# A change to a kernel

A Trainium2 kernel in raw Bass. Each change is traced through the code before it is run; then its result is given, and at the end why.

## The inputs

From the reference program:

~~~python
D_MODEL = 1024
BATCH = 1
SEQ = 512
DEPTH = 2
GDN_HEADS = 4
GDN_DK = 128
GDN_DV = 128
GDN_CONV = 4
GDN_CHUNK = 64
RWKV_HEADS = 8
RWKV_N = 64
RWKV_DECAY_LORA = 64
RWKV_AAA_LORA = 64
RWKV_GATE_LORA = 128
RWKV_LN_EPS = 64e-5
NSA_HEADS = 16
NSA_GROUPS = 2
NSA_HD = 64
CMP_LEN = 32
CMP_STRIDE = 16
CMP_HIDDEN = 256
SEL_BLOCK = 64
SEL_TOPN = 16
WINDOW = 512
NSA_QBLOCK = 64
ROPE_THETA = 500000.0
ROPE_DIM = NSA_HD // 4
D_FF = 4 * D_MODEL
NORM_EPS = 1e-6
GDN_QK_W = GDN_HEADS * GDN_DK
GDN_V_W = GDN_HEADS * GDN_DV
GDN_CONV_W = 2 * GDN_QK_W + GDN_V_W
GDN_W = GDN_CONV_W + GDN_V_W + 2 * GDN_HEADS
RWKV_W = RWKV_HEADS * RWKV_N
RWKV_IN_W = 3 * RWKV_W + RWKV_DECAY_LORA + RWKV_AAA_LORA + RWKV_GATE_LORA
AB_IN_W = GDN_W + RWKV_IN_W
AB_OUT_W = GDN_V_W + RWKV_W
NSA_KV_W = NSA_GROUPS * NSA_HD
NSA_IN_W = NSA_HEADS * NSA_HD + 6 * NSA_KV_W + 3 * NSA_HEADS
NSA_OUT_W = NSA_HEADS * NSA_HD
N_EVEN = (DEPTH + 1) // 2
N_ODD = DEPTH // 2
~~~

The reference program's inputs, by name, type and shape:

~~~text
x: float32 [1, 512, 1024]
positions: int32 [1, 512]
norm_mix_pre: float32 [2, 1024]
norm_mix_post: float32 [2, 1024]
norm_ffn_pre: float32 [2, 1024]
norm_ffn_post: float32 [2, 1024]
w_ffn_up: float32 [2, 1024, 4096]
w_ffn_down: float32 [2, 4096, 1024]
ab_w_in: float32 [1, 1024, 3848]
ab_w_out: float32 [1, 1024, 1024]
gdn_conv: float32 [1, 4, 1536]
gdn_a_log: float32 [1, 4]
gdn_dt_bias: float32 [1, 4]
gdn_norm: float32 [1, 128]
rwkv_mu: float32 [1, 1792]
rwkv_w0: float32 [1, 512]
rwkv_w2: float32 [1, 64, 512]
rwkv_a0: float32 [1, 512]
rwkv_a2: float32 [1, 64, 512]
rwkv_g2: float32 [1, 128, 512]
rwkv_k_k: float32 [1, 512]
rwkv_k_a: float32 [1, 512]
rwkv_r_k: float32 [1, 8, 64]
rwkv_ln_w: float32 [1, 512]
rwkv_ln_b: float32 [1, 512]
nsa_w_in: float32 [1, 1024, 1840]
nsa_w_out: float32 [1, 1024, 1024]
nsa_pe_k: float32 [1, 32, 64]
nsa_w1_k: float32 [1, 2048, 256]
nsa_w2_k: float32 [1, 256, 64]
nsa_pe_v: float32 [1, 32, 64]
nsa_w1_v: float32 [1, 2048, 256]
nsa_w2_v: float32 [1, 256, 64]
~~~

## The kernel

This version passes the check below. Parts that the changes do not touch are left out, as marked.

~~~python
from contextlib import ExitStack
import numpy as np
import concourse.bass as bass
from concourse import mybir
F32 = mybir.dt.float32
F32R = mybir.dt.float32r
I32 = mybir.dt.int32
ALU = mybir.AluOpType
ACT = mybir.ActivationFunctionType
AX = mybir.AxisListType
P = 128
T = 512
NT = T // P
D = 1024
# ... lines 15 to 17 left out
RING = 4
GH, RH = 4, 8
# ... lines 20 to 26 left out
HALF = 8
LEVELS = 7
C_IN0 = 0
# ... lines 30 to 37 left out
def columns(parts):
    at, off = 0, {}
    for name, n in parts:
# ... lines 41 to 54 stand in the diff
        lo, hi = C_OFF[name]
        c[:, lo:hi] = np.asarray(a, np.float32).reshape(P, hi - lo)
    r, q = np.arange(P)[:, None], np.arange(P)[None, :]
    put("ident", r == q)
    put("ones", np.ones((P, P)))
    put("strict", r < q)
    put("incl", r <= q)
    put("bones", (r // 64) == (q // 64))
    half = (r < 64).astype(np.float32)
    cum = np.concatenate([(r < q) - half, (r <= q) - half], 1) * -np.exp(np.float32(-0.5))
# ... lines 65 to 81 left out
        self.e, self.sem, self.base, self.n = eng, sem, 0, 0
    def link(self, ins):
        ins.then_inc(self.sem, 1)
        self.n += 1
        self.e.wait_ge(self.sem, self.base + self.n)
    def sig(self, ins, sem, value):
        ins.then_inc(sem, 1)
        self.e.wait_ge(sem, value)
# ... lines 90 to 97 left out
def program(nc, wstream, x, pos, params, consts, rows, out):
    with ExitStack() as ctx:
        sems = {}
        def sem(name):
            if name not in sems:
                sems[name] = ctx.enter_context(nc.semaphore(name))
            return sems[name]
        def sb(name, shape, dt=F32, c=ctx):
            return c.enter_context(nc.sbuf_tensor(name, shape, dt))
        bank = [ctx.enter_context(nc.psum_tensor(f"bank{i}", [P, 512], F32)) for i in range(8)]
        ring = sb("ring", [P, RING, D])
        con = sb("con", [P, C_N])
        par = sb("par", [P, P_N])
        xres = sb("xres", [P, NT, D])
# ... lines 112 to 115 left out
        rowbuf = sb("rowbuf", [P, D])
        spare = sb("spare", [P, 1])
        spare_act = sb("spare_act", [P, 1])
        st = sb("st", [P, 32])
        def C(name):
            return con[:, C_OFF[name][0]:C_OFF[name][1]]
        def PR(name):
            return par[:, P_OFF[name][0]:P_OFF[name][1]]
        ident, ones, incl, bones = C("ident"), C("ones"), C("incl"), C("bones")
        eps = C("eps")[:, 0:1]
        ln_eps = C("eps")[:, 1:2]
        x_d = x.rearrange("(i p) d -> p i d", p=P)
# ... lines 128 to 139 left out
        gst = sb("gst", [P, 4, 16], c=l0)
        gs = sb("gs", [P, NT, 7, GH], c=l0)
        QB, KB, VB, RB, KRB, VRB, WA, GD = 0, 4, 8, 12, 16, 20, 24, 25
# ... lines 143 to 149 stand in the diff
        tmpc = sb("tmpc", [P, 2, T], c=l0p)
        l0p.close()
# ... lines 152 to 199 left out
        slot_sems = [sem(f"w_loaded{s}") for s in range(RING)]
        def slot(c):
            return ring[:, c % RING, :]
        def stored(c):
            b = SLOT[c] if c < NTB else None
            if b is None or b >= 24:
# ... lines 206 to 213 stand in the diff
                sp.dma_start(slot(c), wstream[bass.ds(it * RING + (base + RING + c), 1)].rearrange("a p d -> (a p) d")).then_inc(slot_sems[c], 16)
            for c in range(RING, C_OUT0):
                sp.wait_ge(sem("w_lo"), c - RING + 1)
                sp.dma_start(slot(c), wstream[stored(c)]).then_inc(slot_sems[c % RING], 16)
            sp.wait_ge(sem("yr_ready"), NT)
            with sp.Fori(0, N_CHUNK // RING - 1 - first) as it:
                for c in range(RING):
                    refill(it, c, first * RING)
        def split_hi(a, dn, c, it=0, per=0):
            a.e.wait_ge(slot_sems[c % RING], it * (16 * per // RING) + 16 * (c // RING + 1))
            a.e.wait_ge(sem("w_used"), it * per + c + 1)
            a.sig(a.e.activation(dn[2][:, c % RING, :], slot(c), ACT.Copy), sem("w_hi"), it * per + c + 1)
        def used(eng, c, it=0, per=0):
            eng.wait_ge(sem("w_used"), it * per + (c + 1 + RING))
        def split_lo(v, dn, c, it=0, per=0):
            v.e.wait_ge(sem("w_hi"), it * per + c + 1)
            v.sig(v.e.tensor_tensor(dn[3][:, c % RING, :], slot(c), dn[2][:, c % RING, :].bitcast(F32), ALU.subtract), sem("w_lo"), it * per + c + 1)
        def weights(pe, c, it=0, per=0):
            pe.wait_ge(sem("w_lo"), it * per + c + 1)
        def mm3(pe, out, lh, ll, rh, rl, start, stop):
            pe.matmul(out, lh, rh, start=start, stop=False)
            pe.matmul(out, lh, rl, start=False, stop=False)
            return pe.matmul(out, ll, rh, start=False, stop=stop)
        NORM_TURN = (0, 2, 3, 5)
        def norm_pe(pe, c, ut):
            if c == 2:
                pe.wait_ge(sem("right_out"), 12)
            elif c % 2:
# ... lines 242 to 248 stand in the diff
                ins.then_inc(sem("turned"), 1)
        def turned(dn, i, h):
            v = (slice(None), slice(4 * h, 4 * h + 4), slice(i * P, (i + 1) * P))
# ... lines 252 to 258 stand in the diff
            for i in range(NT):
# ... lines 260 to 266 stand in the diff
                if i >= 1:
                    high(i - 1)
            high(NT - 1)
        def norm_dve(v, c, dn, ut, row):
            def low(i):
                for h in range(2):
                    hi, lo, src = turned(dn, i, h)
                    v.e.wait_ge(sem("high_done"), 8 * NORM_TURN[c] + 2 * i + h + 1)
                    v.link(v.e.tensor_tensor(lo, src, hi.bitcast(F32), ALU.subtract))
            v.e.wait_ge(sem("pre_loaded"), 16 * (c + 1))
            for i in range(NT):
# ... lines 278 to 284 stand in the diff
        def pre_in(act, c, row):
            act.dma_start(row[:, :], rows[5 + c:6 + c, :].to_broadcast([P, D])).then_inc(sem("pre_loaded"), 16)
        def post_act(a, c, ready, scratch):
            for i in range(NT):
# ... lines 289 to 291 left out
                a.link(a.e.activation(scratch(i), ffo[:, i, :], ACT.Square, accum_out=st[:, 16 + i:17 + i]))
# ... lines 293 to 311 left out
        rk = xres[:, 0:2, :].rearrange("p a (b t) -> p (a b) t", b=2)
        sq = xres[:, 2, :].rearrange("p (b t) -> p b t", b=2)
        tmpd = xres[:, 3, :].rearrange("p (b t) -> p b t", b=2)
        LW_BANK = (5, 6, 7, 4)
        Z_BANK = (3, 0, 1, 2)
        def F(b):
# ... lines 318 to 326 stand in the diff
                              start=True, stop=True).then_inc(sem("a_ready"), 1)
            def w_lora():
                pe.wait_ge(sem("wd_tanh"), 1)
                for i in range(NT):
                    if i == 0:
                        pe.wait_ge(sem("a_done"), 4)
                    pe.matmul(bank[LW_BANK[i]][:, :], fT[0:64, WA, PAD + i * P:PAD + (i + 1) * P], PR("w2a2")[0:64, :],
                              start=True, stop=True).then_inc(sem("lw_ready"), 1)
            def turn_ba():
                pe.wait_ge(sem("lw_in"), 4)
                for i in range(NT):
# ... lines 338 to 346 stand in the diff
                pe.matmul(bank[6 if j < 4 else 7][0:8, :], window, sq[:, j % 2, :], start=(j in (0, 4)), stop=(j in (3, 11))).then_inc(sem("ss_ready"), 1)
            def spread_norm(j):
                if j in (0, 4):
                    pe.wait_ge(sem("inv_norm"), 1 if j == 0 else 2)
# ... lines 351 to 357 stand in the diff
                    pe.wait_ge(sem("normed"), 4)
                    pe.wait_ge(sem("bonus_sb"), 1)
# ... lines 360 to 410 left out
        def pass_over(pe, c):
            pe.wait_ge(slot_sems[c % RING], 16 * (c // RING + 1))
# ... lines 413 to 415 left out
        def proj0_dve(v):
            e = v.e
            def shift(p):
                j, b = MIXED.index(p), SLOT[p]
                e.wait_ge(sem("diff"), j + 1)
                v.sig(e.scalar_tensor_tensor(F(b), tmpd[:, j % 2, :], PR("mu")[:, b - RB:b - RB + 1], F(b), ALU.mult, ALU.add), sem("shifted"), j + 1)
            def conv(b):
# ... lines 423 to 428 left out
                for i in range(1, 4):
                    ins = e.scalar_tensor_tensor(acc, tap(b, i), cw(i), acc, ALU.mult, ALU.add)
                    v.link(ins) if i < 3 else ins.then_inc(sem("conv_done"), 1)
            def log_decay():
                for i in range(NT):
                    e.wait_ge(sem("lw_ready"), i + 1)
                    e.tensor_tensor(lws[:, i, :], bank[LW_BANK[i]][:, :], PR("w0"), ALU.add).then_inc(sem("lw_in"), 1)
            def gates_in():
                e.wait_ge(sem("zba_ready"), 1)
# ... lines 438 to 460 stand in the diff
                e.wait_ge(sem("sq_done"), b + 1)
                v.link(e.tensor_scalar(rk[:, b, :], aT[:, b, :], -1.0, PR("k_a")[:, b:b + 1], ALU.add, ALU.mult))
                v.link(e.scalar_tensor_tensor(F(KRB + b), rk[:, b, :], 1.0, F(KRB + b), ALU.add, ALU.mult))
            def receptance(b):
                e.scalar_tensor_tensor(rk[:, b, :], F(RB + b), PR("r_k")[:, b:b + 1], F(KRB + b), ALU.mult, ALU.mult).then_inc(sem("rk_done"), 1)
            def inverse(n):
                e.wait_ge(sem("root"), n)
                e.reciprocal(nr[:, :], nr[:, :]).then_inc(sem("nr_done"), 1)
            def inverse_lo(n):
                e.wait_ge(sem("nr_hi"), n)
                e.tensor_tensor(nrl[:, :], nr[:, :], nrh[:, :].bitcast(F32), ALU.subtract).then_inc(sem("inv_norm"), 1)
            def normed(j):
                e.wait_ge(sem("spread"), j + 1)
                n = bank[5 + j % 2 if j < 4 else 4 + j % 4][:, :]
                if j < 4:
                    v.sig(e.tensor_tensor(kkT[:, j, :], kkT[:, j, :], n, ALU.mult), sem("normed"), j + 1)
                    e.scalar_tensor_tensor(aT[:, j, :], kkT[:, j, :], -1.0, aT[:, j, :], ALU.mult, ALU.mult)
                elif j < 8:
                    e.scalar_tensor_tensor(F(j - 4), F(j - 4), float(P) ** -0.5, n, ALU.mult, ALU.mult).then_inc(sem("normed"), 1)
                else:
# ... lines 481 to 486 stand in the diff
                    shift(p - 1)
                if p == 6:
                    gates_in()
# ... lines 490 to 494 left out
                if p == 10:
                    gate_sums()
# ... lines 497 to 503 stand in the diff
                if p == 13:
                    inverse_lo(1)
# ... lines 506 to 522 left out
        def proj0_pool(g):
            e = g.e
            e.tensor_copy(spread[:, 0:4, :].rearrange("p b (h c) -> p (b h) c", h=2), ident[:, 0:8].unsqueeze(2).to_broadcast([P, 8, 64]))
            e.tensor_copy(spread[:, 4:12, :], ident[:, 0:8].unsqueeze(2).to_broadcast([P, 8, P])).then_inc(sem("by_pool"), 1)
            for j, p in enumerate(MIXED):
# ... lines 528 to 531 left out
                e.tensor_tensor(tmpd[:, j % 2, :], fT[:, b, PAD - 1:PAD - 1 + T], F(b), ALU.subtract).then_inc(sem("diff"), 1)
        def proj0_act(a):
            e = a.e
            def square(j, src):
                if j >= 2:
                    e.wait_ge(sem("ss_ready"), j - 1)
                e.activation(sq[:, j % 2, :], src, ACT.Square).then_inc(sem("sq_done"), 1)
            def key_norm(b):
                e.wait_ge(sem("shifted"), MIXED.index(KK0 + b) + 1)
                a.link(e.activation(kkT[:, b, :], F(KRB + b), ACT.Copy, scale=PR("k_k")[:, b:b + 1]))
                square(b, kkT[:, b, :])
            def a_gate():
                for b in range(4):
                    e.wait_ge(sem("a_ready"), b + 1)
                    e.activation(aT[:, b, :], bank[4 + b][:, :], ACT.Sigmoid, bias=PR("a0")[:, b:b + 1]).then_inc(sem("a_done"), 1)
            def log_decay():
                for i in range(NT):
# ... lines 549 to 565 stand in the diff
                    e.wait_ge(sem("inv_norm"), 1)
                e.activation(nr[:, :], bank[6 if n == 1 else 7][0:8, :], ACT.Sqrt, bias=eps[0:8]).then_inc(sem("root"), 1)
            def root_hi(n):
# ... lines 569 to 571 left out
                e.activation(nrh[:, :], nr[:, :], ACT.Copy).then_inc(sem("nr_hi"), 1)
# ... lines 573 to 575 left out
            for p in range(NTB):
# ... lines 577 to 604 left out
                if SLOT[p] is None:
                    e.activation(baT[:, :], bank[p % 4][0:8, :], ACT.Copy).then_inc(sem("fT_in"), 1)
                else:
                    e.activation(F(SLOT[p]), bank[p % 4][:, :], ACT.Copy).then_inc(sem("fT_in"), 1)
# ... lines 609 to 632 left out
        def chunk_pool(g):
            e = g.e
            e.memset(Sr[:, :, :], 0.0).then_inc(sem("state_init"), 1)
            def gates(n):
                if n:
                    e.wait_ge(sem("gbc_ready"), n)
                e.tensor_copy(gB[:, :, :], gs[:, n, 0, :].unsqueeze(2).to_broadcast([P, GH, P])).then_inc(sem("gB_in"), 1)
            def decays(n):
                e.wait_ge(sem("d_exp"), n + 1)
                g.link(e.tensor_tensor(Ds[:, n % 2], Dn[:, n % 2], rep4(C("strict")), ALU.mult))
                g.sig(e.tensor_tensor(Dn[:, n % 2], Dn[:, n % 2], rep4(incl), ALU.mult), sem("d_masked"), n + 1)
# ... lines 644 to 878 left out
        def chunk_act(a):
# ... lines 880 to 905 left out
            def turned_vr(n):
                e.wait_ge(sem("pre_turned"), 5 * n + 5)
                e.activation(fT[:, VRB:VRB + 4, tcol(n)], b4(6), ACT.Copy).then_inc(sem("vrt_sb"), 1)
            def level_u(n, lv):
                for g in range(3):
# ... lines 911 to 913 left out
                    e.activation(as_half(dst, lv), src, ACT.Copy).then_inc(sem("tc_sb"), 1)
                for g in range(3):
                    e.wait_ge(sem("u_turned"), X_PER * n + 3 * (lv - 1) + g + 1)
                    e.activation(U[:, 2 * g:2 * g + 2, :], b4(U_BANKS[g])[:, 0:2, :], ACT.Copy).then_inc(sem("u_sb"), 1)
            def turned_t(n):
                for g in range(3):
                    e.wait_ge(sem("tt_turned"), 3 * n + g + 1)
                    e.activation(TT[:, 4 * g:4 * g + 4, :], b4(g), ACT.Copy).then_inc(sem("tt_sb"), 1)
            def recur(m):
# ... lines 923 to 928 left out
                e.activation(Wb[:, :], bank[5][:, :], ACT.Copy).then_inc(sem("w_sb"), 1)
# ... lines 930 to 934 left out
                e.activation(Ub[:, :], bank[7][:, :], ACT.Copy).then_inc(sem("ub_sb"), 1)
# ... lines 936 to 964 left out
        def chunk_dve(v):
# ... lines 966 to 992 left out
            def start_t(n, g):
# ... lines 994 to 996 left out
                e.tensor_tensor(t, t, rep4(ident), ALU.add).then_inc(sem("t_sb"), 1)
# ... lines 998 to 1002 left out
            def level_t(n, lv):
                for g in range(3):
                    e.wait_ge(sem("y_ready"), X_PER * n + 3 * (lv - 1) + g + 1)
                    t = half_of(Ti[:, 2 * g:2 * g + 2].rearrange("p a b c -> p (a b) c"), lv, 0)
                    e.tensor_tensor(t, as_half(bank[g][:, 0:2 * P], lv), t, ALU.add).then_inc(sem("t_sb"), 1)
# ... lines 1008 to 1013 left out
            def recur(m):
# ... lines 1015 to 1025 left out
                if m:
                    e.wait_ge(sem("o1_sb"), m)
                    e.tensor_tensor(o, b4(4), o, ALU.subtract).then_inc(sem("o_done"), 1)
# ... lines 1029 to 1096 left out
        def out0_pool(g):
            e = g.e
            e.wait_ge(sem("aux_loaded"), 16)
            for i in range(NT):
# ... lines 1101 to 1104 left out
                g.sig(e.tensor_tensor(vt, vt, rowbuf[:, 512:1024].rearrange("p (b c) -> p b c", b=4), ALU.add), sem("by_pool"), 1 + i + 1)
# ... lines 1106 to 1110 left out
        def out0_act(a):
            e = a.e
            e.dma_start(rowbuf[:, :], rows[4:5, :].to_broadcast([P, D])).then_inc(sem("aux_loaded"), 16)
            for i in range(NT):
                e.activation(tile4(t2, i), o_of(i), ACT.Square).then_inc(sem("sq_done"), 1)
            a.link(e.activation(z[:, :, :], z[:, :, :], ACT.Silu))
            e.sem_inc(sem("z_silu"), 1)
            for i in range(NT):
                e.wait_ge(sem("normed"), 12 + i + 1)
                e.activation(t1[:, i, :], y_n[:, i, :], ACT.Square).then_inc(sem("sq_done"), 1)
            e.wait_ge(sem("ss_sb"), 1)
# ... lines 1122 to 1128 stand in the diff
        def out0_dve(v):
            e = v.e
            hd = lambda x: x.rearrange("p b (c d) -> p b c d", c=2)
            h8 = lambda k, i: hst[:, k, i, :].rearrange("p (b c) -> p b c", c=2)
            w3 = lambda x: x.unsqueeze(3).to_broadcast([P, 4, 2, 64])
            for i in range(NT):
                y = fT[:, RB:RB + 4, PAD + i * P:PAD + (i + 1) * P]
                v.link(e.tensor_reduce(h8(2, i), hd(y), AX.X, ALU.add))
                v.link(e.tensor_scalar(h8(2, i), h8(2, i), 1.0 / 64, None, ALU.mult))
                v.sig(e.tensor_tensor(hd(tile4(y_n, i)), hd(y), w3(h8(2, i)), ALU.subtract), sem("normed"), 12 + i + 1)
# ... lines 1139 to 1144 left out
            e.wait_ge(sem("root"), 3)
            v.sig(e.reciprocal(hst[:, 1, :, 0:GH], hst[:, 0, :, 0:GH]), sem("inv_norm"), 3)
# ... lines 1147 to 1149 left out
            for i in range(NT):
                yn = tile4(y_n, i)
                v.link(e.tensor_tensor(hd(yn), hd(yn), w3(h8(4, i)), ALU.mult))
                v.link(e.tensor_tensor(y_n[:, i, :], y_n[:, i, :], rowbuf[:, 0:512], ALU.mult))
                e.wait_ge(sem("by_pool"), 1 + i + 1)
                v.link(e.tensor_tensor(yn, yn, v_of(i), ALU.add))
                v.sig(e.tensor_tensor(y_n[:, i, :], bank[4 + i][:, :], y_n[:, i, :], ALU.mult), sem("m_sb"), i + 1)
            for i in range(NT):
                for h in range(2):
                    e.wait_ge(sem("high_done"), 8 + 2 * i + h + 1)
                    hi, lo, src = turned(DM, i, h)
                    v.link(e.scalar_tensor_tensor(lo, src, PR("gnorm") if h == 0 else 1.0, hi.bitcast(F32), ALU.mult, ALU.subtract))
        def out0_pe(pe):
            for i in range(NT):
                ins = pe.matmul(bank[4 + i][:, :], fT[:, GD, PAD + i * P:PAD + (i + 1) * P], PR("g2"), start=True, stop=True)
            ins.then_inc(sem("g_ready"), 1)
            for i in range(NT):
# ... lines 1167 to 1172 left out
                ins.then_inc(sem("turned"), 1)
# ... lines 1174 to 1186 left out
        def row_in(act, r):
            act.dma_start(rowbuf[:, :], rows[r:r + 1, :].to_broadcast([P, D])).then_inc(sem("row_loaded"), 16)
        def oproj_act(a, c, first):
            if c == 0:
                a.e.dma_start(xres[:, :, :], x_d).then_inc(sem("aux_loaded"), 16)
# ... lines 1192 to 1195 left out
            def ready(i):
# ... lines 1197 to 1200 left out
                a.sig(a.e.activation(ffo[:, i, 512:1024], bank[2 * i + 1][:, :], ACT.Copy), sem("ffo_right"), 4 * c + i + 1)
# ... lines 1202 to 1217 left out
        def first_hi(a, dn, c):
            for k in range(2):
                split_hi(a, dn, c + k)
        def first_lo(v, dn, c):
            for k in range(2):
                split_lo(v, dn, c + k)
# ... lines 1224 to 1254 left out
        def mlp_act(a, first, c):
            e, hb = a.e, 2 * HF * c
            for it in range(2):
                for s in range(MB):
# ... lines 1259 to 1264 left out
                    if 1 <= s <= HF:
                        e.wait_ge(sem("h_sq"), it * HF + (hb + s))
                        a.sig(e.activation(hh[:, s - 1, :], hraw[:, (s - 1) % 2, :], ACT.Copy), sem("h_hi"), it * HF + (hb + s))
# ... lines 1268 to 1270 left out
        def mlp_dve(v, first, c):
# ... lines 1272 to 1275 left out
            for it in range(2):
                for s in range(MB):
# ... lines 1278 to 1283 left out
                    if 1 <= s <= HF:
                        e.wait_ge(sem("h_hi"), it * HF + (hb + s))
                        v.sig(e.tensor_tensor(hl[:, s - 1, :], hraw[:, (s - 1) % 2, :], hh[:, s - 1, :].bitcast(F32), ALU.subtract), sem("h_lo"), it * HF + (hb + s))
                        e.sem_inc(sem("hraw_free"), 1)
                    for half, end in ((0, HF + HF // 2 - 1), (1, MB - 1)):
                        if s == end and (it, half) != (1, 1):
                            used(e, first + s, it, MB)
                            for i in range(NT):
                                o = ffo[:, i, 512 * half:512 * half + 512]
                                nm = "right_out" if half else "left_out"
                                v.sig(e.tensor_tensor(o, bank[4 * (1 - half) + i][:, :], o, ALU.add), sem(nm), it * 4 + (12 * c + 4 + i + 1))
            def ready(i):
# ... lines 1296 to 1299 left out
                v.sig(e.tensor_tensor(ffo[:, i, 512:1024], bank[i][:, :], ffo[:, i, 512:1024], ALU.add), sem("right_out"), 12 * c + 8 + i + 1)
# ... lines 1301 to 1416 left out
        def prep_act(a):
# ... lines 1418 to 1433 left out
            for n in range(20):
                e.wait_ge(sem("q_turned"), n + 1)
                hi, _, src, scale = split_task(n)
# ... lines 1437 to 1451 left out
        def prep_dve(v):
# ... lines 1453 to 1474 left out
            for n in range(20):
                hi, lo, src, scale = split_task(n)
# ... lines 1477 to 1497 left out
                v.link(e.tensor_scalar(vcb[:, :, j, :], vcr[:, :, :], C("hsel")[:, j:j + 1], None, ALU.mult))
            e.wait_ge(sem("q_hi"), 21)
            v.link(e.tensor_tensor(kcT[:, 1, :], bank[1][:, 0:64], kcT[:, 0, :].bitcast(F32), ALU.subtract))
        def prep_pe(pe):
# ... lines 1502 to 1520 left out
            for kv in range(2):
                queries(kv)
                pe.wait_ge(sem("xp_done"), kv + 1)
                for c in range(4):
                    ch = C_CMP + 4 * kv + c
                    pe.wait_ge(slot_sems[ch % RING], 16 * (ch // RING + 1))
# ... lines 1527 to 1550 left out
            pe.transpose(bank[1][:, 0:64], kcp[:, :, :].rearrange("p a d -> p (a d)"), ident[0:64, 0:64]).then_inc(sem("kcT_ready"), 1)
# ... lines 1552 to 1574 left out
        def cmp_act(a):
# ... lines 1576 to 1579 left out
            for k in range(2):
                e.wait_ge(sem("cs_sub"), k + 1)
                a.sig(e.activation(sc_c[:, 2 * k:2 * k + 2], sc_c[:, 2 * k:2 * k + 2], ACT.Exp), sem("cs_exp"), k + 1)
            for i in range(NT):
                e.wait_ge(sem("pc_turned"), i + 1)
                e.activation(pcT[:, i, :, :], b4(4 + i % 2), ACT.Copy).then_inc(sem("pcT_done"), 1)
        def cmp_dve(v):
# ... lines 1587 to 1591 left out
            for k in range(2):
# ... lines 1593 to 1604 left out
                v.sig(e.tensor_tensor(s2, s2, w(0, k), ALU.subtract), sem("cs_sub"), k + 1)
# ... lines 1606 to 1686 left out
        def turned_out(eng, g, i):
# ... lines 1688 to 1693 left out
            else:
                eng.activation(dst, src, ACT.Copy).then_inc(sem("pT_act"), 1)
        def att_act(a):
            e = a.e
            def exps(g, i):
                w = (i + 1) * P
                e.wait_ge(sem("s_max"), NT * g + i + 1)
                e.activation(pb[:, i, 0:w], bank[i][:, 0:w], ACT.Exp, bias=nmax[:, g % 2, i:i + 1]).then_inc(sem("p_sb"), 1)
# ... lines 1702 to 1709 left out
        def att_dve(v):
# ... lines 1711 to 1714 left out
            def combine(g):
# ... lines 1716 to 1722 left out
                e.tensor_tensor(om[:, b], o[:, :, 0:HD], w.unsqueeze(2).to_broadcast([P, NT, HD]), ALU.mult).then_inc(sem("combined"), 1)
# ... lines 1724 to 1737 left out
        def yturn_pe(pe):
            for i in range(NT):
                for k in range(KD):
                    ins = pe.transpose(bank[2 * i + k // 4][:, (k % 4) * P:(k % 4 + 1) * P], yat[:, i, k * P:(k + 1) * P], ident)
# ... lines 1742 to 1748 stand in the diff
        def yturn_dve(v):
            for i in range(NT):
                for h in range(2):
                    v.e.wait_ge(sem("high_done"), 32 + 2 * i + h + 1)
                    hi, lo, src = turned(DM, i, h)
                    v.link(v.e.tensor_tensor(lo, src, hi.bitcast(F32), ALU.subtract))
# ... lines 1755 to 1771 stand in the diff
            chunk_pool(g)
            meet(pool, 3)
# ... lines 1774 to 1787 left out
            g.link(pool.memset(ffo[:, :, :], 0.0))
            meet(pool, 12)
# ... lines 1790 to 1798 stand in the diff
            chunk_pe(pe)
            meet(pe, 3)
# ... lines 1801 to 1803 left out
            norm_pe(pe, 1, utok)
# ... lines 1805 to 1819 left out
            norm_pe(pe, 3, utok)
            meet(pe, 12)
            mlp_pe(pe, C_MLP1, 1)
# ... lines 1823 to 1834 stand in the diff
            chunk_act(a)
            meet(act, 3)
# ... lines 1837 to 1839 left out
            norm_act(a, 1, DM, utok)
            first_hi(a, DM, C_MLP0)
# ... lines 1842 to 1860 left out
            norm_act(a, 3, DM, utok)
            first_hi(a, DM, C_MLP1)
            meet(act, 12)
            row_in(act, 3)
            mlp_act(a, C_MLP1, 1)
            mlp_post_act(a, 1)
# ... lines 1867 to 1881 stand in the diff
            chunk_dve(v)
            meet(dve, 3)
# ... lines 1884 to 1886 left out
            norm_dve(v, 1, DM, utok, prerow)
            first_lo(v, DM, C_MLP0)
# ... lines 1889 to 1912 left out
def kernel(**inputs):
# ... lines 1914 to 1941 left out
    par = {
# ... lines 1943 to 1952 left out
    params = _np.concatenate([par[name] for name, _ in PAR_PARTS], 1)
# ... lines 1954 to 1969 left out
~~~

## The check

Each version is built for the chip and then run in the instruction-level simulator with its race detector on. The run must end, and the outputs must be finite and agree with the reference within bounds. A version can fail by a data race, a semaphore race, a deadlock, NaN or inf, wrong values, a read of memory that it has not written, or a refusal by the build. The simulator fills memory that was never written with NaN and refuses most reads of bytes that still belong to an earlier tile.

## Change 1, to the kernel above

~~~diff
--- before.py
+++ after.py
@@ -41,14 +41,15 @@
         off[name] = (at, at + n)
         at += n
     return off, at
-CONST_PARTS = [("ident", P), ("ones", P), ("strict", P), ("incl", P), ("bones", P), ("cum", 2 * P),
+CONST_PARTS = [("ident", P), ("eps", 4), ("ones", P), ("strict", P), ("incl", P), ("bones", P), ("cum", 2 * P),
                ("pairs", P), ("same", (LEVELS - 1) * P), ("row", 31), ("rows2", 32), ("neg", P), ("cmask", NT * NCMP), ("cneg", NT * NCMP),
-               ("ifreq", HALF), ("hsel", 4), ("eps", 4)]
+               ("ifreq", HALF), ("hsel", 4)]
 C_OFF, C_N = columns(CONST_PARTS)
-PAR_PARTS = [("conv", 48), ("gnorm", 1), ("mu", 14),
-             ("k_k", 4), ("k_a", 4), ("r_k", 4), ("a0", 4), ("pe_k", 16), ("pe_v", 16),
-             ("w2a2", 512), ("g2", 512), ("w2k", 128), ("w2v", 128), ("alog", 4), ("dtb", 4), ("w0", 512)]
+C_EARLY = C_OFF["eps"][1]
+PAR_PARTS = [("mu", 14), ("a0", 4), ("k_k", 4), ("k_a", 4), ("r_k", 4), ("dtb", 4), ("alog", 4), ("w2a2", 512),
+             ("conv", 48), ("gnorm", 1), ("pe_k", 16), ("pe_v", 16), ("g2", 512), ("w2k", 128), ("w2v", 128), ("w0", 512)]
 P_OFF, P_N = columns(PAR_PARTS)
+P_EARLY = P_OFF["w2a2"][1]
 def constants():
     c = np.zeros((P, C_N), np.float32)
     def put(name, a):
@@ -143,7 +144,7 @@
         bonus = sb("bonus", [P, NT, RH], c=l0)
         kkT = sb("kkT", [P, 4, T], c=l0)
         aT = sb("aT", [P, 4, T], c=l0)
-        utok0 = kkT[:, :, :].rearrange("p (a b) t -> p a (b t)", a=2)
+        sq0 = kkT[:, :, :].rearrange("p (a b) t -> p a (b t)", a=2)
         l0p = ExitStack()
         D0 = dense(l0p, "0")
         baT = sb("baT", [2 * GH, T], c=l0p)
@@ -206,8 +207,17 @@
                 return {BA: 26, 0: 24, 2: 25}.get(c, c)
             return b // 4 * 8 + b % 4 if b < 12 else (b - 12) // 4 * 8 + 4 + b % 4
         def stream(sp):
-            for c in range(RING):
+            def load(c):
                 sp.dma_start(slot(c), wstream[stored(c)]).then_inc(slot_sems[c], 16)
+            for i in range(NT):
+                sp.dma_start(xres[:, i, :], x_d[:, i, :]).then_inc(sem(f"x_in{i}"), 16)
+            load(0)
+            load(1)
+            sp.dma_start(par[:, 0:P_EARLY], params[:, 0:P_EARLY]).then_inc(sem("par_early"), 16)
+            load(2)
+            sp.dma_start(par[:, P_EARLY:], params[:, P_EARLY:]).then_inc(sem("par_loaded"), 16)
+            sp.dma_start(con[:, C_EARLY:], consts[:, C_EARLY:]).then_inc(sem("con_loaded"), 16)
+            load(3)
             first = C_OUT0 // RING - 1
             def refill(it, c, base):
                 sp.wait_ge(sem("w_lo"), it * RING + (base + c + 1))
@@ -242,7 +252,7 @@
                 pe.wait_ge(sem("ffo_left"), 4 * (c // 2) + 4)
                 pe.wait_ge(sem("ffo_right"), 4 * (c // 2) + 4)
             for i in range(NT):
-                pe.wait_ge(sem("norm_u"), 4 * c + i + 1)
+                pe.wait_ge(sem("norm_u"), 4 * c + 4 + i + 1)
                 for k in range(KD):
                     ins = pe.transpose(bank[2 * i + k // 4][:, (k % 4) * P:(k % 4 + 1) * P],
                                        ut[:, i % 2, k * P:(k + 1) * P], ident)
@@ -252,7 +262,7 @@
             return dn[0][v], dn[1][v], bank[2 * i + h][:, :].rearrange("p (k t) -> p k t", k=4)
         def norm_act(a, c, dn, ut):
             def high(i):
-                a.e.wait_ge(sem("turned"), 4 * NORM_TURN[c] + i + 1)
+                a.e.wait_ge(sem("turned"), 4 + 4 * NORM_TURN[c] + i + 1)
                 for h in range(2):
                     hi, _, src = turned(dn, i, h)
                     a.sig(a.e.activation(hi, src, ACT.Copy), sem("high_done"), 8 * NORM_TURN[c] + 2 * i + h + 1)
@@ -260,7 +270,7 @@
                 if c > 0:
                     a.e.wait_ge(sem("x_updated"), 4 * (c - 1) + i + 1)
                 if i >= 2:
-                    a.e.wait_ge(sem("turned"), 4 * NORM_TURN[c] + i - 1)
+                    a.e.wait_ge(sem("turned"), 4 + 4 * NORM_TURN[c] + i - 1)
                 a.link(a.e.activation(ut[:, i % 2, :], xres[:, i, :], ACT.Square, accum_out=st[:, i:i + 1]))
                 a.sig(a.e.activation(st[:, 4 + i:5 + i], st[:, i:i + 1], ACT.Sqrt, bias=eps, scale=1.0 / D),
                       sem("norm_root"), 4 * c + i + 1)
@@ -278,7 +288,7 @@
                 v.e.wait_ge(sem("norm_root"), 4 * c + i + 1)
                 v.link(v.e.reciprocal(st[:, 8 + i:9 + i], st[:, 4 + i:5 + i]))
                 v.sig(v.e.scalar_tensor_tensor(ut[:, i % 2, :], xres[:, i, :], st[:, 8 + i:9 + i], row[:, :], ALU.mult, ALU.mult),
-                      sem("norm_u"), 4 * c + i + 1)
+                      sem("norm_u"), 4 * c + 4 + i + 1)
                 if i >= 1:
                     low(i - 1)
             low(NT - 1)
@@ -318,9 +328,68 @@
             return fT[:, b, PAD:]
         def tap(b, i):
             return fT[:, b, 1 + i:1 + i + T]
+        def first_turned(i, h):
+            v = (slice(None), slice(4 * h, 4 * h + 4), slice(i * P, (i + 1) * P))
+            return D0[0][v], D0[1][v], bank[2 * i + h][:, :].rearrange("p (k t) -> p k t", k=4)
+        def norm_pe0(pe):
+            for i in range(NT):
+                for h in range(2):
+                    pe.wait_ge(sem("norm_u"), 2 * i + h + 1)
+                    for q in range(4):
+                        ins = pe.transpose(bank[2 * i + h][:, q * P:(q + 1) * P], xres[:, i, (4 * h + q) * P:(4 * h + q + 1) * P], ident)
+                    ins.then_inc(sem("turned"), 1)
+        def norm_act0(a):
+            e = a.e
+            def root(i):
+                e.wait_ge(sem(f"x_in{i}"), 16)
+                a.link(e.activation(sq0[:, i % 2, :], xres[:, i, :], ACT.Square, accum_out=st[:, i:i + 1]))
+                e.activation(st[:, 4 + i:5 + i], st[:, i:i + 1], ACT.Sqrt, bias=eps, scale=1.0 / D).then_inc(sem("norm_root"), 1)
+            def high(i):
+                for h in range(2):
+                    hi, _, src = first_turned(i, h)
+                    e.wait_ge(sem("turned"), 2 * i + h + 1)
+                    e.activation(hi, src, ACT.Copy).then_inc(sem("high_done"), 1)
+            e.wait_ge(sem("con_early"), 16)
+            e.activation(spare_act[:, :], eps, ACT.Square)
+            root(0)
+            root(1)
+            high(0)
+            root(2)
+            high(1)
+            root(3)
+            split_hi(a, D0, 0)
+            high(2)
+            split_hi(a, D0, 1)
+            high(3)
+        def norm_dve0(v):
+            e = v.e
+            def scale(i):
+                e.wait_ge(sem("norm_root"), i + 1)
+                v.link(e.reciprocal(st[:, 8 + i:9 + i], st[:, 4 + i:5 + i]))
+                for h in range(2):
+                    w = slice(512 * h, 512 * h + 512)
+                    e.scalar_tensor_tensor(xres[:, i, w], xres[:, i, w], st[:, 8 + i:9 + i], rowbuf[:, w], ALU.mult, ALU.mult).then_inc(sem("norm_u"), 1)
+            def low(i):
+                for h in range(2):
+                    hi, lo, src = first_turned(i, h)
+                    e.wait_ge(sem("high_done"), 2 * i + h + 1)
+                    e.tensor_tensor(lo, src, hi.bitcast(F32), ALU.subtract)
+            e.wait_ge(sem("pre_loaded"), 16)
+            scale(0)
+            scale(1)
+            low(0)
+            scale(2)
+            low(1)
+            scale(3)
+            split_lo(v, D0, 0)
+            low(2)
+            split_lo(v, D0, 1)
+            low(3)
         def proj0_pe(pe):
             uh, ul, wh, wl = D0
             def a_lora():
+                pe.wait_ge(sem("par_early"), 16)
+                pe.wait_ge(sem("con_loaded"), 16)
                 pe.wait_ge(sem("shifted"), 1)
                 for b in range(4):
                     pe.matmul(bank[4 + b][:, :], PR("w2a2")[64:128, b * P:(b + 1) * P], fT[64:128, WA, PAD:],
@@ -338,9 +407,9 @@
                     ins = pe.transpose(bank[4][:, 8 * i:8 * i + 8], baT[:, i * P:(i + 1) * P], ident[0:8, 0:8])
                 ins.then_inc(sem("zba_ready"), 1)
             def gate_sums():
-                pe.wait_ge(sem("g_done"), 1)
+                pe.wait_ge(sem("gate_step"), 3)
                 pe.matmul(bank[5][:, 0:16].rearrange("p (i h) -> p i h", i=NT), incl, gs[:, :, 0, :], start=True, stop=True)
-                pe.matmul(bank[5][:, 16:32].rearrange("p (i h) -> p i h", i=NT), ones, gs[:, :, 0, :], start=True, stop=True).then_inc(sem("gc_ready"), 1)
+                pe.matmul(bank[5][:, 16:32].rearrange("p (i h) -> p i h", i=NT), ones, gs[:, :, 0, :], start=True, stop=True).then_inc(sem("gate_step"), 1)
             def squares(j):
                 pe.wait_ge(sem("sq_done"), j + 1)
                 window = C("rows2")[:, 15 - 2 * j:23 - 2 * j] if j < 4 else C("row")[:, 19 - j:27 - j]
@@ -351,7 +420,7 @@
                 if j == 0:
                     pe.wait_ge(sem("by_pool"), 1)
                 if j == 0:
-                    pe.wait_ge(sem("gc_sb"), 1)
+                    pe.wait_ge(sem("gate_step"), 5)
                 elif 2 <= j < 4:
                     pe.wait_ge(sem("normed"), j - 1)
                 elif j == 4:
@@ -438,23 +507,23 @@
                 ba = bank[4][:, 0:32].rearrange("p (i c) -> p i c", i=NT)
                 e.tensor_copy(gst[:, 0, :].rearrange("p (i c) -> p i c", i=NT), ba[:, :, 0:4])
                 e.tensor_tensor(gst[:, 1, :].rearrange("p (i c) -> p i c", i=NT), ba[:, :, 4:8],
-                                PR("dtb").unsqueeze(1).to_broadcast([P, NT, GH]), ALU.add).then_inc(sem("gates_in"), 1)
+                                PR("dtb").unsqueeze(1).to_broadcast([P, NT, GH]), ALU.add).then_inc(sem("gate_step"), 1)
             def gate_log():
-                e.wait_ge(sem("gate_ln"), 1)
+                e.wait_ge(sem("gate_step"), 2)
                 v.link(e.scalar_tensor_tensor(gst[:, 2, :], gst[:, 1, :], 0.0, gst[:, 2, :], ALU.max, ALU.add))
                 sp = gst[:, 2, :].rearrange("p (i h) -> p i h", i=NT)
                 g3 = gst[:, 3, 0:4].unsqueeze(1).to_broadcast([P, NT, GH])
                 v.link(e.tensor_tensor(sp, sp, g3, ALU.mult))
-                e.tensor_scalar(gs[:, :, 0, :], sp, -1.0, None, ALU.mult).then_inc(sem("g_done"), 1)
+                e.tensor_scalar(gs[:, :, 0, :], sp, -1.0, None, ALU.mult).then_inc(sem("gate_step"), 1)
                 e.tensor_copy(gs[:, :, 3, :], gst[:, 0, :].rearrange("p (i h) -> p i h", i=NT))
                 e.tensor_scalar(gs[:, :, 6, :], gst[:, 0, :].rearrange("p (i h) -> p i h", i=NT), -1.0, None, ALU.mult)
             def gate_sums():
-                e.wait_ge(sem("gc_ready"), 1)
+                e.wait_ge(sem("gate_step"), 4)
                 gc = bank[5][:, 0:16].rearrange("p (i h) -> p i h", i=NT)
                 gt = bank[5][:, 16:32].rearrange("p (i h) -> p i h", i=NT)
                 v.link(e.tensor_copy(gs[:, :, 1, :], gc))
                 v.link(e.tensor_copy(gs[:, :, 5, :], gt))
-                e.tensor_tensor(gs[:, :, 4, :], gs[:, :, 5, :], gs[:, :, 1, :], ALU.subtract).then_inc(sem("gc_sb"), 1)
+                e.tensor_tensor(gs[:, :, 4, :], gs[:, :, 5, :], gs[:, :, 1, :], ALU.subtract).then_inc(sem("gate_step"), 1)
             def key_scale(b):
                 if b == 0:
                     e.wait_ge(sem("a_done"), 4)
@@ -481,6 +550,9 @@
                     e.tensor_tensor(F(j - 4), F(j - 4), n, ALU.mult).then_inc(sem("normed"), 1)
             for p in range(NTB):
                 split_lo(v, D0, p + 2)
+                if p == 1:
+                    e.wait_ge(sem("par_early"), 16)
+                    e.wait_ge(sem("par_loaded"), 16)
                 if p == 4:
                     log_decay()
                 if p and p - 1 in MIXED:
@@ -497,7 +569,7 @@
                 if CONV0 + 1 <= p < CONV0 + 13:
                     conv(p - CONV0 - 1)
                 if p == 12:
-                    e.wait_ge(sem("gexp_done"), 1)
+                    e.wait_ge(sem("gate_step"), 6)
                     e.tensor_scalar(gs[:, :, 2, :], gs[:, :, 2, :], -1.0, None, ALU.mult)
                 if p == 12:
                     inverse(1)
@@ -549,17 +621,17 @@
                     e.wait_ge(sem("lw_in"), i + 1)
                     e.activation(lws[:, i, :], lws[:, i, :], ACT.Sigmoid)
             def gate_log():
-                e.wait_ge(sem("gates_in"), 1)
+                e.wait_ge(sem("gate_step"), 1)
                 a.link(e.activation(gst[:, 0, :], gst[:, 0, :], ACT.Sigmoid))
                 a.link(e.activation(gst[:, 2, :], gst[:, 1, :], ACT.Abs))
                 a.link(e.activation(gst[:, 2, :], gst[:, 2, :], ACT.Exp, scale=-1.0))
                 a.link(e.activation(gst[:, 3, 0:4], PR("alog"), ACT.Exp))
-                e.activation(gst[:, 2, :], gst[:, 2, :], ACT.Ln, bias=1.0).then_inc(sem("gate_ln"), 1)
+                e.activation(gst[:, 2, :], gst[:, 2, :], ACT.Ln, bias=1.0).then_inc(sem("gate_step"), 1)
             def gate_exps():
-                e.wait_ge(sem("gc_sb"), 1)
+                e.wait_ge(sem("gate_step"), 5)
                 e.activation(gs[:, :, 2, :], gs[:, :, 1, :], ACT.Exp)
                 e.activation(gs[:, :, 4, :], gs[:, :, 4, :], ACT.Exp)
-                e.activation(gs[:, :, 5, :], gs[:, :, 5, :], ACT.Exp).then_inc(sem("gexp_done"), 1)
+                e.activation(gs[:, :, 5, :], gs[:, :, 5, :], ACT.Exp).then_inc(sem("gate_step"), 1)
             def root(n):
                 e.wait_ge(sem("ss_ready"), 4 if n == 1 else 12)
                 if n == 2:
@@ -1122,7 +1194,7 @@
             a.link(e.activation(hst[:, 0, :, 0:GH], hst[:, 0, :, 0:GH], ACT.Sqrt, bias=eps, scale=1.0 / P))
             a.sig(e.activation(hst[:, 3, :, :], hst[:, 3, :, :], ACT.Sqrt, bias=ln_eps, scale=1.0 / 64), sem("root"), 3)
             for i in range(NT):
-                e.wait_ge(sem("turned"), 4 + i + 1)
+                e.wait_ge(sem("turned"), 8 + i + 1)
                 for h in range(2):
                     hi, _, src = turned(DM, i, h)
                     a.sig(e.activation(hi, src, ACT.Copy, scale=PR("gnorm") if h == 0 else 1.0), sem("high_done"), 8 + 2 * i + h + 1)
@@ -1742,7 +1814,7 @@
                 ins.then_inc(sem("turned"), 1)
         def yturn_act(a):
             for i in range(NT):
-                a.e.wait_ge(sem("turned"), 16 + i + 1)
+                a.e.wait_ge(sem("turned"), 20 + i + 1)
                 for h in range(2):
                     hi, _, src = turned(DM, i, h)
                     a.sig(a.e.activation(hi, src, ACT.Copy), sem("high_done"), 32 + 2 * i + h + 1)
@@ -1755,17 +1827,12 @@
         block = ctx.enter_context(nc.Block())
         @block.sync
         def _(sp):
-            sp.dma_start(con[:, :], consts).then_inc(sem("con_loaded"), 16)
-            sp.dma_start(xres[:, :, :], x_d).then_inc(sem("x_moved"), 16)
-            sp.dma_start(par[:, :], params).then_inc(sem("par_loaded"), 16)
             stream(sp)
         @block.gpsimd
         def _(pool):
             g = Chain(pool, sem("pool_chain"))
-            pool.wait_ge(sem("con_loaded"), 16)
             g.link(pool.memset(spare[:, :], 0.0))
             g.link(pool.memset(fT[:, :, 0:PAD], 0.0))
-            pool.wait_ge(sem("par_loaded"), 16)
             meet(pool, 1)
             proj0_pool(g)
             meet(pool, 2)
@@ -1790,9 +1857,8 @@
         @block.tensor
         def _(pe):
             pe.sem_inc(sem("w_used"), RING)
-            pe.wait_ge(sem("con_loaded"), 16)
-            norm_pe(pe, 0, utok0)
-            pe.wait_ge(sem("par_loaded"), 16)
+            pe.wait_ge(sem("con_early"), 16)
+            norm_pe0(pe)
             meet(pe, 1)
             proj0_pe(pe)
             meet(pe, 2)
@@ -1823,12 +1889,9 @@
         @block.scalar
         def _(act):
             a = Chain(act, sem("act_chain"))
+            act.dma_start(con[:, 0:C_EARLY], consts[:, 0:C_EARLY]).then_inc(sem("con_early"), 16)
             pre_in(act, 0, rowbuf)
-            act.wait_ge(sem("con_loaded"), 16)
-            act.wait_ge(sem("x_moved"), 16)
-            norm_act(a, 0, D0, utok0)
-            first_hi(a, D0, C_IN0)
-            act.wait_ge(sem("par_loaded"), 16)
+            norm_act0(a)
             meet(act, 1)
             proj0_act(a)
             meet(act, 2)
@@ -1867,15 +1930,11 @@
             for i in range(NT):
                 act.wait_ge(sem("x_updated"), 12 + i + 1)
                 act.dma_start(out_d[:, i, :], xres[:, i, :]).then_inc(sem("x_moved"), 16)
-            act.wait_ge(sem("x_moved"), 16 + 16 * NT)
+            act.wait_ge(sem("x_moved"), 16 * NT)
         @block.vector
         def _(dve):
             v = Chain(dve, sem("dve_chain"))
-            dve.wait_ge(sem("con_loaded"), 16)
-            dve.wait_ge(sem("x_moved"), 16)
-            norm_dve(v, 0, D0, utok0, rowbuf)
-            first_lo(v, D0, C_IN0)
-            dve.wait_ge(sem("par_loaded"), 16)
+            norm_dve0(v)
             meet(dve, 1)
             proj0_dve(v)
             meet(dve, 2)
~~~

### Trace

1. Hunks in order.
 - `CONST_PARTS`: `eps` moves behind `ident`. `PAR_PARTS` is reordered. `C_EARLY` and `P_EARLY` are new.
 - `utok0` becomes `sq0`, still over `kkT`.
 - `stream` now loads `xres` in four pieces (`x_in0..3`), `par` in two, the rest of `con`, and ring slots 0 to 3.
 - `norm_pe`, `norm_act`, `norm_dve`, `out0_act`, `yturn_act`: offsets on `norm_u` and `turned`.
 - New `norm_pe0`, `norm_act0`, `norm_dve0` use `xres` in place, banks 0 to 7, `D0`, `st` and `spare_act`.
 - `a_lora` and `proj0_dve` take over the constant and parameter waits.
 - Six gate semaphores become `gate_step`.
 - Engine heads lose their load waits. The final `x_moved` count drops by 16.

2. Layout. `C_EARLY` = 128 + 4 = 132, so the early piece is columns 0:132 (`ident`, `eps`) and the other is 132 onward. `P_EARLY` = 14 + 4·4 + 4 + 4 + 512 = 550. `a0`, `k_k`, `dtb`, `alog` and `w2a2` all lie below it. Both pairs are disjoint and cover the tensors. Printed accesses go by name through `C_OFF` and `P_OFF`, and `params` is concatenated from `PAR_PARTS`, so the reorder is consistent.

3. Who orders the early constants? ACT reads `eps` after `e.wait_ge(sem("con_early"), 16)`. PE reads `ident` in `norm_pe0` after its own `con_early` wait. DVE reads no constant in `norm_dve0`. Pool reads `ident` in `proj0_pool`, after `meet(pool, 1)`, which PE and ACT reach only past `con_early`. The body of `meet` is left out; its use by Pool, PE, ACT and DVE under one number makes it a rendezvous.

4. Who orders the late constants? `incl`, `ones` and `rows2` are read on PE. PE waits `con_loaded` in `a_lora`. `w_lora` needs `a_done` 4, which follows `a_ready`, so `a_lora` precedes it; `turn_ba` needs `lw_in`, and `gate_sums` needs the gate chain behind that. `squares(0)` needs `sq_done`, hence a `shifted` of a KK block; its place relative to `a_lora` in PE's program is in left-out lines 360 to 410. Since `key_scale(0)` sits behind `a_done`, an early `a_lora` is indicated. Later phases come after a meet that PE has passed.

5. Parameters. DVE waits `par_early` and `par_loaded` at p == 1, before the first `shift`, which needs `p and p - 1 in MIXED`. `log_decay` at p == 4 reads `w0` later still. ACT reads `a0` after `a_ready`, which PE increments past `par_early`. `k_k` follows `shifted` from DVE, and `alog` follows `gate_step` 1, also from DVE. PE reads `w2a2` directly behind its wait. The removed heads are all replaced by a path.

6. First norm data flow, i = 0. The DMA raises `x_in0` to 16. ACT squares `xres[:, 0]` into `sq0[:, 0]` and links, then Sqrt raises `norm_root` to 1. DVE waits 1, links the reciprocal, and scales columns 0:512 and 512:1024 in place, with `norm_u` 1 and 2. DVE's overwrite follows ACT's read because Sqrt comes after the linked Square. PE waits 1, transposes blocks 0 to 3 into bank 0, `turned` 1; waits 2, blocks 4 to 7 into bank 1, `turned` 2. ACT copies bank 0 at `turned` 1, `high_done` 1; DVE subtracts at `high_done` 1. At i = 3 the values are `norm_u` 7 and 8, banks 6 and 7, `turned` 7 and 8, `high_done` 7 and 8.

7. Bank conflicts? The Trainium skill (PSUM page) makes any two engines on one bank and quadrant a collision. Each bank is written once by PE, then read by ACT, then by DVE, each behind a count. While PE fills 2i+1, ACT reads 2i. No overlap.

8. Deadlock? ACT runs root 0, root 1, high 0, root 2, high 1, root 3, split 0, high 2, split 1, high 3. DVE runs scale 0, scale 1, low 0, scale 2, low 1, scale 3, `split_lo` 0, low 2, `split_lo` 1, low 3. high 1 needs scale 1, issued before low 0. high 2 needs scale 2, which needs root 2, ahead of high 1. `split_lo` 0 needs `w_hi` 1, ahead of high 2. `split_hi` needs `w_used` 1 and 2, met by PE's opening `sem_inc` of 4, and slot loads that wait on nothing. Every edge points backward.

9. Is clobbering `xres` fatal for the residual? `rk`, `sq` and `tmpd` already overlay it, and `oproj_act` at c == 0 reloads it from `x_d`. It is not. `sq0` over `kkT` is ACT-written on both sides, and `key_norm` comes later in ACT's queue, behind the link on each Square into `sq0`.

10. Counts afterwards. `turned` is 8 after norm 0. `out0_act` waits 9 to 12; norm 1 (`NORM_TURN` 2) waits 13 to 16; norm 2 (3) 17 to 20; `yturn_act` 21 to 24; norm 3 (5) 25 to 28. `norm_u` is 8, then c = 1 waits 9 to 12 and c = 3 waits 17 to 20. `high_done` still gets 8. `norm_root` still gets 4. `x_moved` now counts only the four stores, 64 = 16·NT.

11. `gate_step`: DVE 1, ACT waits 1 and gives 2, DVE waits 2 and gives 3, PE waits 3 and gives 4, DVE waits 4 and gives 5, ACT waits 5 and gives 6, DVE waits 6. PE's extra wait for 5 in `spread_norm` reads the same ladder. Every increment follows the one below it, so no wait can be met by a wrong one. Semaphore names: about seven added, six gone.

12. The weak place: `low` drops `v.link`, so the two subtracts of `low(3)` carry no increment and nothing on DVE waits for them before `meet(dve, 1)`. PE then reads `D0[1]`. The PSUM page warns that a sequencer-only increment is no completion signal. Whether `meet` attaches to an engine instruction or drains is in left-out lines, so this cannot be closed from print. `proj0_act` and `proj0_dve` also leave results unlinked (`lws`, `gs` row 6), though later linked work may cover those.

13. `spare_act` takes a Square of `eps`; ACT writes it and nothing printed reads it. Operands are legal SBUF columns starting in quadrant 0.

14. Weighing: counts, layout, orders and banks all close. The riskiest access is PE's read of the last `D0[1]` quarter, ordered only by `meet(dve, 1)`. If that meet does not cover completion, a data race would come first. With a rendezvous that does cover it, the version should run cleanly, which is the likelier forecast.

Verdict before the run: it passes the check (chance of passing: 69 in 100).

### Result

The version passed the check. It also gave the right result on a Trainium2 chip.

## Why change 1 passed

A near version read memory that it had not written, or went out of bounds:

~~~text
RuntimeError: Attempt to read data for sbuf tensor spare_act (id: 14) accessed memory that's uninitialized
~~~

From that version to this one (the hunks that bear on the fault; 14 others are left out):

~~~diff
--- before.py
+++ after.py
@@ -338,10 +338,9 @@
                     for q in range(4):
                         ins = pe.transpose(bank[2 * i + h][:, q * P:(q + 1) * P], xres[:, i, (4 * h + q) * P:(4 * h + q + 1) * P], ident)
-                    ins.then_inc(sem("turned_half"), 1)
+                    ins.then_inc(sem("turned"), 1)
         def norm_act0(a):
             e = a.e
-            e.activation(spare_act[:, :], spare_act[:, :], ACT.Square)
             def root(i):
-                e.wait_ge(sem("x_moved"), 16 * (i + 1))
+                e.wait_ge(sem(f"x_in{i}"), 16)
                 a.link(e.activation(sq0[:, i % 2, :], xres[:, i, :], ACT.Square, accum_out=st[:, i:i + 1]))
                 e.activation(st[:, 4 + i:5 + i], st[:, i:i + 1], ACT.Sqrt, bias=eps, scale=1.0 / D).then_inc(sem("norm_root"), 1)
@@ -349,7 +348,8 @@
                 for h in range(2):
                     hi, _, src = first_turned(i, h)
-                    e.wait_ge(sem("turned_half"), 2 * i + h + 1)
-                    e.activation(hi, src, ACT.Copy).then_inc(sem("first_high"), 1)
+                    e.wait_ge(sem("turned"), 2 * i + h + 1)
+                    e.activation(hi, src, ACT.Copy).then_inc(sem("high_done"), 1)
             e.wait_ge(sem("con_early"), 16)
+            e.activation(spare_act[:, :], eps, ACT.Square)
             root(0)
             root(1)
~~~

What decides is the extra ACT instruction at the head of `norm_act0`, whose output `spare_act` no printed line reads. Its source must have been written. Here it is `e.activation(spare_act[:, :], eps, ACT.Square)`, placed after `e.wait_ge(sem("con_early"), 16)`. `eps` lies in columns 128 to 131, inside the piece `con[:, 0:C_EARLY]` (columns 0 to 131) whose DMA raises `con_early` by 16. The DMA page says that the full 16 means all data has landed.

The near version's first act there was `e.activation(spare_act[:, :], spare_act[:, :], ACT.Square)`, ahead of every wait in `norm_act0`. No printed line writes `spare_act` before it; the Pool memset at the start of its block fills `spare`, another tensor. The message names `spare_act` as uninitialized, so tensor and instruction agree.

The deciding rule, no read of memory that was never written, is the check's own and is what the message reports. The `con_early` wait stands in both versions; for this instruction, what differs is the operand and the place behind the wait. The other lines shown change semaphore names and one count.

The trace in hindsight. The decision rested on steps 3 and 13 together: ACT reads `eps` "after `e.wait_ge(sem("con_early"), 16)`", and `spare_act` is only written. Step 14 instead ranked the last `D0[1]` quarter as the riskiest access.

The recount agrees: `P_EARLY` 550, `turned` waits 9 to 28, `norm_u` 9 to 12 and 17 to 20, `x_moved` 64, `gate_step` 1 to 6.

Step 4 leaned on the unseen place of `squares(0)`, steps 3 and 12 on the unseen body of `meet`. The simulator's race detector raised nothing there, and the chip run gave the right result; neither shows how `meet` orders the last two subtracts.

To carry over. When a warm-up instruction with an unused result is added at a kernel's start, check that its source operand was written, and that the wait on that write comes before it.
